# Attention softmax normalisation: reciprocals spread by ScalarE and transposed on TensorE, with the norms step issued ahead of the second pair's value product

A Trainium2 kernel in raw Bass, reviewed for correctness before it was run.

## The reference

~~~python
import jax, jax.numpy as jnp
from jax import lax
import numpy as np
D_MODEL = 1024
BATCH = 1
SEQ = 512
DEPTH = 2
GRID_W = 64
CTX_LEN = 256
HEAD_DIM = 64
ROPE_BASE = 10000.0
EPS = 1e-6
NEG = -1e30
A_Q_HEADS = D_MODEL // (2 * HEAD_DIM)
A_KV_HEADS = 2
WINDOW = 128
BLOCK = 128
B_DV = 128
B_DK = 64
B_HEADS = D_MODEL // (2 * B_DV)
GATE_RANK = 16
GATE_TAU = 16.0
GLA_CHUNK = 64
C_HEADS = D_MODEL // HEAD_DIM
NA_ROWS = 8
NA_COLS = 16
NA_QCOLS = 16
NA_KCOLS = 32
D_FF = -(-8 * D_MODEL // (3 * 256)) * 256
A_Q = A_Q_HEADS * HEAD_DIM
A_KV = A_KV_HEADS * HEAD_DIM
B_QK = B_HEADS * B_DK
B_V = B_HEADS * B_DV
AB_SIZES = (A_Q, A_KV, A_KV, B_QK, B_QK, B_V, B_V, GATE_RANK, GATE_RANK)
AB_SPLITS = [int(s) for s in np.cumsum(AB_SIZES)[:-1]]
AB_IN = int(sum(AB_SIZES))
AB_OUT = A_Q + B_V
N_EVEN = (DEPTH + 1) // 2
N_ODD = DEPTH // 2
kernel_name = "hybrid_window_gla_natten_dit_block"
def rms_norm(x, g):
    xf = x.astype(jnp.float32)
    y = xf * lax.rsqrt(jnp.mean(xf * xf, axis=-1, keepdims=True) + EPS)
    return (y * g.astype(jnp.float32)).astype(x.dtype)
def to_heads(t, n):
    b, s, _ = t.shape
    return t.reshape(b, s, n, -1).transpose(0, 2, 1, 3)
def from_heads(t):
    b, n, s, d = t.shape
    return t.transpose(0, 2, 1, 3).reshape(b, s, n * d)
def axial_angles(T):
    nf = HEAD_DIM // 4
    inv = ROPE_BASE ** (-jnp.arange(nf, dtype=jnp.float32) / nf)
    t = jnp.arange(T)
    row = (t // GRID_W).astype(jnp.float32)
    col = (t % GRID_W).astype(jnp.float32)
    return row[:, None] * inv[None, :], col[:, None] * inv[None, :]
def rope_2d(t, ang_r, ang_c):
    half = t.shape[-1] // 2
    def rot(u, ang):
        u1, u2 = jnp.split(u, 2, axis=-1)
        cos = jnp.cos(ang).astype(u.dtype)
        sin = jnp.sin(ang).astype(u.dtype)
        return jnp.concatenate([u1 * cos - u2 * sin, u2 * cos + u1 * sin], axis=-1)
    return jnp.concatenate([rot(t[..., :half], ang_r), rot(t[..., half:], ang_c)], axis=-1)
def window_attention(q, k, v, qc, kc, vc, sink, need_ctx):
    b, hq, T, dh = q.shape
    hkv = k.shape[1]
    g = hq // hkv
    nb = T // BLOCK
    scale = dh ** -0.5
    qb = q.reshape(b, hkv, g, nb, BLOCK, dh)
    def band(t):
        tp = jnp.pad(t, ((0, 0), (0, 0), (BLOCK, BLOCK), (0, 0))).reshape(b, hkv, nb + 2, BLOCK, dh)
        return jnp.concatenate([tp[:, :, :-2], tp[:, :, 1:-1], tp[:, :, 2:]], axis=3)
    kb, vb = band(k), band(v)
    s_loc = jnp.einsum('bhgnqd,bhnkd->bhgnqk', qb, kb).astype(jnp.float32) * scale
    qpos = jnp.arange(nb)[:, None] * BLOCK + jnp.arange(BLOCK)[None, :]
    kpos = (jnp.arange(nb)[:, None] - 1) * BLOCK + jnp.arange(3 * BLOCK)[None, :]
    valid = ((jnp.abs(qpos[:, :, None] - kpos[:, None, :]) <= WINDOW)
             & (kpos >= 0)[:, None, :] & (kpos < T)[:, None, :])
    s_loc = jnp.where(valid, s_loc, NEG)
    s_ctx = jnp.einsum('bhgnqd,bhld->bhgnql', qb, kc).astype(jnp.float32) * scale
    sink_f = sink.astype(jnp.float32).reshape(1, hkv, g, 1, 1, 1)
    sink_l = jnp.broadcast_to(sink_f, s_loc.shape[:-1] + (1,))
    p = jax.nn.softmax(jnp.concatenate([s_loc, s_ctx, sink_l], axis=-1), axis=-1)
    nk = 3 * BLOCK
    L = kc.shape[2]
    o = (jnp.einsum('bhgnqk,bhnkd->bhgnqd', p[..., :nk].astype(v.dtype), vb)
         + jnp.einsum('bhgnql,bhld->bhgnqd', p[..., nk:nk + L].astype(v.dtype), vc))
    o = o.reshape(b, hq, T, dh)
    oc = None
    if need_ctx:
        qcb = qc.reshape(b, hkv, g, L, dh)
        sc = jnp.einsum('bhgqd,bhkd->bhgqk', qcb, kc).astype(jnp.float32) * scale
        sink_c = jnp.broadcast_to(sink.astype(jnp.float32).reshape(1, hkv, g, 1, 1), sc.shape[:-1] + (1,))
        pc = jax.nn.softmax(jnp.concatenate([sc, sink_c], axis=-1), axis=-1)
        oc = jnp.einsum('bhgqk,bhkd->bhgqd', pc[..., :L].astype(vc.dtype), vc).reshape(b, hq, L, dh)
    return o, oc
def gla_chunked(q, k, v, log_a, s0):
    b, h, T, dk = q.shape
    dv = v.shape[-1]
    n = T // GLA_CHUNK
    r = lambda t: t.reshape(b, h, n, GLA_CHUNK, t.shape[-1])
    q, k, v, la = r(q), r(k), r(v), r(log_a)
    cum = jnp.cumsum(la, axis=3)
    cum_last = cum[:, :, :, -1:, :]
    qg = q * jnp.exp(cum)
    kg = k * jnp.exp(-cum)
    kd = k * jnp.exp(cum_last - cum)
    causal = jnp.tril(jnp.ones((GLA_CHUNK, GLA_CHUNK), dtype=bool))
    att = jnp.where(causal, jnp.einsum('bhncd,bhnsd->bhncs', qg, kg), 0.0)
    o = jnp.einsum('bhncs,bhnsv->bhncv', att, v)
    ds = jnp.einsum('bhncd,bhncv->bhndv', kd, v)
    decay = jnp.exp(cum_last[:, :, :, 0, :])
    def step(s, inp):
        dcy, d = inp
        return dcy[..., None] * s + d, s
    s_fin, s_in = lax.scan(step, s0, (jnp.moveaxis(decay, 2, 0), jnp.moveaxis(ds, 2, 0)))
    s_in = jnp.moveaxis(s_in, 0, 2)
    o = o + jnp.einsum('bhncd,bhndv->bhncv', qg, s_in)
    return o.reshape(b, h, T, dv), s_fin
def gla_final_state(k, v, log_a):
    cum = jnp.cumsum(log_a, axis=2)
    kd = k * jnp.exp(cum[:, :, -1:, :] - cum)
    return jnp.einsum('bhtd,bhtv->bhdv', kd, v)
def bidir_gla(q, k, v, lf, lb, qc, kc, vc, lfc, lbc, need_ctx):
    flip = lambda t: t[:, :, ::-1]
    b, h, _, dk = q.shape
    dv = v.shape[-1]
    oc = None
    if need_ctx:
        zero = jnp.zeros((b, h, dk, dv), jnp.float32)
        oc_f, sc_f = gla_chunked(qc, kc, vc, lfc, zero)
        oc_b, sc_b = gla_chunked(flip(qc), flip(kc), flip(vc), flip(lbc), zero)
        oc = oc_f + flip(oc_b)
    else:
        sc_f = gla_final_state(kc, vc, lfc)
        sc_b = gla_final_state(flip(kc), flip(vc), flip(lbc))
    o_f, _ = gla_chunked(q, k, v, lf, sc_f)
    o_b, _ = gla_chunked(flip(q), flip(k), flip(v), flip(lb), sc_b)
    return o_f + flip(o_b), oc
def parallel_window_gla(hl, hc, w_in, w_out, sink, gf_w, gf_b, gb_w, gb_b, norm_g, ang_r, ang_c, need_ctx):
    def project(h):
        aq, ak, av, bq, bk, bv, bo, rf, rb = jnp.split(h @ w_in, AB_SPLITS, axis=-1)
        log_f = jax.nn.log_sigmoid((rf @ gf_w + gf_b).astype(jnp.float32)) / GATE_TAU
        log_b = jax.nn.log_sigmoid((rb @ gb_w + gb_b).astype(jnp.float32)) / GATE_TAU
        a = (to_heads(aq, A_Q_HEADS), to_heads(ak, A_KV_HEADS), to_heads(av, A_KV_HEADS))
        g = (to_heads(bq, B_HEADS).astype(jnp.float32) * B_DK ** -0.5,
             to_heads(bk, B_HEADS).astype(jnp.float32),
             to_heads(bv, B_HEADS).astype(jnp.float32),
             to_heads(log_f, B_HEADS), to_heads(log_b, B_HEADS))
        return a, g, bo
    (aq, ak, av), (bq, bk, bv, lf, lb), bo = project(hl)
    (aqc, akc, avc), (bqc, bkc, bvc, lfc, lbc), boc = project(hc)
    aq = rope_2d(aq, ang_r, ang_c)
    ak = rope_2d(ak, ang_r, ang_c)
    oa, oac = window_attention(aq, ak, av, aqc, akc, avc, sink, need_ctx)
    ob, obc = bidir_gla(bq, bk, bv, lf, lb, bqc, bkc, bvc, lfc, lbc, need_ctx)
    def gla_out(o, og):
        o = o * lax.rsqrt(jnp.mean(o * o, axis=-1, keepdims=True) + EPS)
        o = o * norm_g.astype(jnp.float32).reshape(B_HEADS, 1, B_DV)
        return from_heads(o).astype(og.dtype) * jax.nn.silu(og)
    yl = jnp.concatenate([from_heads(oa), gla_out(ob, bo)], axis=-1) @ w_out
    yc = None
    if need_ctx:
        yc = jnp.concatenate([from_heads(oac), gla_out(obc, boc)], axis=-1) @ w_out
    return yl, yc
def neighbourhood_attention(q, k, v, kc, vc, rel_bias):
    b, h, T, dh = q.shape
    rows = T // GRID_W
    kh = min(NA_ROWS, rows)
    scale = dh ** -0.5
    n_seg = GRID_W // NA_QCOLS
    kg = k.reshape(b, h, rows, GRID_W, dh)
    vg = v.reshape(b, h, rows, GRID_W, dh)
    qcol = np.arange(GRID_W).reshape(n_seg, NA_QCOLS)
    cs = np.clip(qcol - NA_COLS // 2, 0, GRID_W - NA_COLS)
    seg_start = np.clip(np.arange(n_seg) * NA_QCOLS - NA_COLS // 2, 0, GRID_W - NA_KCOLS)
    keycol = seg_start[:, None] + np.arange(NA_KCOLS)[None, :]
    col_ok = (keycol[:, None, :] >= cs[:, :, None]) & (keycol[:, None, :] < cs[:, :, None] + NA_COLS)
    col_off = np.clip(keycol[:, None, :] - qcol[:, :, None] + NA_COLS - 1, 0, 2 * NA_COLS - 2)
    bias_cols = rel_bias.astype(jnp.float32)[:, :, col_off]
    col_ok = jnp.asarray(col_ok)[:, :, None, :]
    def row_block(args):
        r, q_row = args
        rs = jnp.clip(r - kh // 2, 0, rows - kh)
        k_seg = lax.dynamic_slice_in_dim(kg, rs, kh, axis=2)[:, :, :, keycol]
        v_seg = lax.dynamic_slice_in_dim(vg, rs, kh, axis=2)[:, :, :, keycol]
        q_seg = q_row.reshape(b, h, n_seg, NA_QCOLS, dh)
        s = jnp.einsum('bhjqd,bhrjkd->bhjqrk', q_seg, k_seg).astype(jnp.float32) * scale
        row_off = rs + jnp.arange(kh) - r + NA_ROWS - 1
        bias = bias_cols[:, row_off].transpose(0, 2, 3, 1, 4)
        s = jnp.where(col_ok, s + bias[None], NEG)
        s_loc = s.reshape(b, h, n_seg, NA_QCOLS, kh * NA_KCOLS)
        s_ctx = jnp.einsum('bhjqd,bhld->bhjql', q_seg, kc).astype(jnp.float32) * scale
        p = jax.nn.softmax(jnp.concatenate([s_loc, s_ctx], axis=-1), axis=-1)
        nloc = kh * NA_KCOLS
        p_loc = p[..., :nloc].reshape(b, h, n_seg, NA_QCOLS, kh, NA_KCOLS).astype(v.dtype)
        o = (jnp.einsum('bhjqrk,bhrjkd->bhjqd', p_loc, v_seg)
             + jnp.einsum('bhjql,bhld->bhjqd', p[..., nloc:].astype(vc.dtype), vc))
        return o.reshape(b, h, GRID_W, dh)
    q_rows = jnp.moveaxis(q.reshape(b, h, rows, GRID_W, dh), 2, 0)
    out = lax.map(row_block, (jnp.arange(rows), q_rows))
    return jnp.moveaxis(out, 0, 2).reshape(b, h, T, dh)
def neighbourhood_mixer(hl, hc, w_in, w_out, rel_bias, need_ctx):
    q, k, v = [to_heads(t, C_HEADS) for t in jnp.split(hl @ w_in, 3, axis=-1)]
    qc, kc, vc = [to_heads(t, C_HEADS) for t in jnp.split(hc @ w_in, 3, axis=-1)]
    yl = from_heads(neighbourhood_attention(q, k, v, kc, vc, rel_bias)) @ w_out
    yc = None
    if need_ctx:
        sc = jnp.einsum('bhqd,bhkd->bhqk', qc, kc).astype(jnp.float32) * HEAD_DIM ** -0.5
        pc = jax.nn.softmax(sc, axis=-1).astype(vc.dtype)
        yc = from_heads(jnp.einsum('bhqk,bhkd->bhqd', pc, vc)) @ w_out
    return yl, yc
def swiglu(h, w_in, w_out):
    g, u = jnp.split(h @ w_in, 2, axis=-1)
    return (jax.nn.silu(g) * u) @ w_out
def setup_inputs(seed: int = 0) -> dict:
    key = jax.random.key(seed)
    ks = jax.random.split(key, 24)
    f32 = jnp.float32
    nrm = lambda k, shape, fan_in: jax.random.normal(k, shape, f32) * fan_in ** -0.5
    gain = lambda k, shape: 1.0 + 0.02 * jax.random.normal(k, shape, f32)
    return {
        "x": jax.random.normal(ks[0], (BATCH, SEQ, D_MODEL), f32),
        "c": jax.random.normal(ks[1], (BATCH, D_MODEL), f32),
        "ctx": jax.random.normal(ks[2], (BATCH, CTX_LEN, D_MODEL), f32),
        "c_ctx": jax.random.normal(ks[3], (D_MODEL,), f32),
        "w_mod": 0.5 * nrm(ks[4], (DEPTH, D_MODEL, 6 * D_MODEL), D_MODEL),
        "b_mod": 0.02 * jax.random.normal(ks[5], (DEPTH, 6 * D_MODEL), f32),
        "g_mix_pre": gain(ks[6], (DEPTH, D_MODEL)),
        "g_mix_post": gain(ks[7], (DEPTH, D_MODEL)),
        "g_ffn_pre": gain(ks[8], (DEPTH, D_MODEL)),
        "g_ffn_post": gain(ks[9], (DEPTH, D_MODEL)),
        "w_ffn_in": nrm(ks[10], (DEPTH, D_MODEL, 2 * D_FF), D_MODEL),
        "w_ffn_out": nrm(ks[11], (DEPTH, D_FF, D_MODEL), D_FF),
        "ab_w_in": nrm(ks[12], (N_EVEN, D_MODEL, AB_IN), D_MODEL),
        "ab_w_out": nrm(ks[13], (N_EVEN, AB_OUT, D_MODEL), AB_OUT),
        "a_sink": jax.random.normal(ks[14], (N_EVEN, A_Q_HEADS), f32),
        "gla_gate_f_w": nrm(ks[15], (N_EVEN, GATE_RANK, B_QK), GATE_RANK),
        "gla_gate_f_b": 0.1 * jax.random.normal(ks[16], (N_EVEN, B_QK), f32),
        "gla_gate_b_w": nrm(ks[17], (N_EVEN, GATE_RANK, B_QK), GATE_RANK),
        "gla_gate_b_b": 0.1 * jax.random.normal(ks[18], (N_EVEN, B_QK), f32),
        "gla_norm_g": gain(ks[19], (N_EVEN, B_V)),
        "na_w_in": nrm(ks[20], (N_ODD, D_MODEL, 3 * D_MODEL), D_MODEL),
        "na_w_out": nrm(ks[21], (N_ODD, D_MODEL, D_MODEL), D_MODEL),
        "na_rel_bias": 0.1 * jax.random.normal(ks[22], (N_ODD, C_HEADS, 2 * NA_ROWS - 1, 2 * NA_COLS - 1), f32),
    }
def reference(x, c, ctx, c_ctx, w_mod, b_mod, g_mix_pre, g_mix_post, g_ffn_pre, g_ffn_post,
              w_ffn_in, w_ffn_out, ab_w_in, ab_w_out, a_sink, gla_gate_f_w, gla_gate_f_b,
              gla_gate_b_w, gla_gate_b_b, gla_norm_g, na_w_in, na_w_out, na_rel_bias):
    T = x.shape[1]
    ang_r, ang_c = axial_angles(T)
    xl, xc = x, ctx
    for i in range(DEPTH):
        need_ctx = i < DEPTH - 1
        ml = (jax.nn.silu(c) @ w_mod[i] + b_mod[i])[:, None, :]
        mc = jax.nn.silu(c_ctx) @ w_mod[i] + b_mod[i]
        sh1, sc1, gt1, sh2, sc2, gt2 = jnp.split(ml, 6, axis=-1)
        csh1, csc1, cgt1, csh2, csc2, cgt2 = jnp.split(mc, 6, axis=-1)
        hl = rms_norm(xl, g_mix_pre[i]) * (1.0 + sc1) + sh1
        hc = rms_norm(xc, g_mix_pre[i]) * (1.0 + csc1) + csh1
        if i % 2 == 0:
            j = i // 2
            yl, yc = parallel_window_gla(hl, hc, ab_w_in[j], ab_w_out[j], a_sink[j],
                                         gla_gate_f_w[j], gla_gate_f_b[j], gla_gate_b_w[j], gla_gate_b_b[j],
                                         gla_norm_g[j], ang_r, ang_c, need_ctx)
        else:
            j = i // 2
            yl, yc = neighbourhood_mixer(hl, hc, na_w_in[j], na_w_out[j], na_rel_bias[j], need_ctx)
        xl = xl + gt1 * rms_norm(yl, g_mix_post[i])
        fl = swiglu(rms_norm(xl, g_ffn_pre[i]) * (1.0 + sc2) + sh2, w_ffn_in[i], w_ffn_out[i])
        xl = xl + gt2 * rms_norm(fl, g_ffn_post[i])
        if need_ctx:
            xc = xc + cgt1 * rms_norm(yc, g_mix_post[i])
            fc = swiglu(rms_norm(xc, g_ffn_pre[i]) * (1.0 + csc2) + csh2, w_ffn_in[i], w_ffn_out[i])
            xc = xc + cgt2 * rms_norm(fc, g_ffn_post[i])
    return xl
_drawn_inputs = setup_inputs
def setup_inputs(seed=0):
    import zlib
    import numpy as np
    out = dict(_drawn_inputs(seed))
    spreads = {}
    factors = {'g_mix_pre': 4.401,
     'g_mix_post': 7.03,
     'g_ffn_pre': 5.18,
     'g_ffn_post': 7.042,
     'a_sink': 64.0,
     'gla_gate_f_b': 5.285,
     'gla_gate_b_b': 6.475,
     'gla_norm_g': 8.0,
     'na_rel_bias': 8.0}
    for name, (base, spread) in spreads.items():
        noise = np.random.default_rng([zlib.crc32(name.encode()), seed]).standard_normal(out[name].shape)
        drawn = base * np.exp(spread * noise) if base else spread * noise
        out[name] = __import__('jax').numpy.asarray(drawn.astype(out[name].dtype))
    for name, factor in factors.items():
        out[name] = (out[name] * factor).astype(out[name].dtype)
    return out
~~~

## The kernel before

This version passed the check below.

Parts that the change does not touch are left out, as marked.

~~~python
from contextlib import ExitStack
import numpy as np
import concourse.bass as bass
from concourse import mybir
F32, F32R, BF16 = mybir.dt.float32, mybir.dt.float32r, mybir.dt.bfloat16
ALU, ACT = mybir.AluOpType, mybir.ActivationFunctionType
AX = mybir.AxisListType.X
P = 128
D = 1024
KT = D // P
SEQ, CTX = 512, 256
LT, CT = SEQ // P, CTX // P
NT = LT + CT
TOK = SEQ + CTX
DFF = 2816
FT = DFF // P
FH = FT // 2
AQ, AKV, BQK, BV, RANK = 512, 128, 256, 512, 16
C_AQ, C_AK, C_AV = 0, AQ, AQ + AKV
C_BQ = C_AV + AKV
C_BK = C_BQ + BQK
C_BV = C_BK + BQK
C_BO = C_BV + BV
AB_IN = C_BO + BV + 2 * RANK
CH = 64
GRID = 64
EPS = 1e-6
NEG = -1e30
SCALE = 0.125
RAW, RING = 3, 3
BIAS_ROW = 31
BIAS_HEAD = 15 * BIAS_ROW
BIAS_PAD = 16
BIAS_RUN = 7 * BIAS_ROW + 48
L_TILES, C_TILES = list(range(LT)), list(range(LT, NT))
UNIT = 1024
VR = AKV + 2 * RANK
# ... lines 38 to 123 left out
MOD_RING, MOD_HOLD = 8, 4
MOD_LATE = 5 * KT
MOD_SPARE = MOD_RING + 4
# ... lines 127 to 144 left out
GLA_TILES = [4, 5, 0, 3, 1, 2]
GATE_BANK = [6, 5, 4, 7]
# ... lines 147 to 183 left out
def build(nc, a, out):
# ... lines 185 to 201 left out
    with ExitStack() as ctx:
        def sb(name, shape, dt=F32, scope=ctx):
            return scope.enter_context(nc.sbuf_tensor(name, shape, dt))
# ... lines 205 to 221 left out
        gate_rows = nc.dram_tensor("gate_rows", (4, 2, D), F32).ap()
# ... lines 223 to 241 left out
        rowsum = sb("rowsum", [P, 2, 4])
        sm = sb("sm", [P, 2, 4, 4])
        raw_max = sb("raw_max", [P, 2, 2])
        ssq_pre, ms_pre, rs_pre = (sb(n, [P, 24]) for n in ("ssq_pre", "ms_pre", "rs_pre"))
# ... lines 246 to 298 left out
        PS = ctx.enter_context(nc.psum_tensor("ps", [P, 8, 512], F32))
        def ps(bank, lo, hi, p0=0, p1=P):
            return PS[p0:p1].rearrange("p b n -> p (b n)")[:, bank * 512 + lo:bank * 512 + hi]
        def sem(name):
            return ctx.enter_context(nc.semaphore(name))
        landed = [sem(f"w_landed{i}") for i in range(RAW)]
        mod_landed = [sem(f"mod_landed{i}") for i in range(MOD_SPARE + MOD_HOLD)]
        (consts_in, par_in, x_in, gw_zero, gw_in, rel_in, stored) = map(sem, (
            "consts_in", "par_in", "x_in", "gw_zero", "gw_in", "rel_in", "stored"))
        gl_min, gl_av, r_out, r_turned, r_in, rope_in = map(sem, ("gl_min", "gl_av", "r_out", "r_turned", "r_in", "rope_in"))
        ident_in, masks_done, c_zero = sem("ident_in"), sem("masks_done"), sem("c_zero")
        w_lo_dve, mod_used, pre_half = sem("w_lo_dve"), sem("mod_used"), sem("pre_half")
        mod_acc, mod_summed, mod_half = sem("mod_acc"), sem("mod_summed"), sem("mod_half")
        (w_hi_done, w_lo_done, w_used, tm_done) = map(sem, ("w_hi_done", "w_lo_done", "w_used", "tm_done"))
        (small_done, par_turned, par_done, c_done) = map(sem, ("small_done", "par_turned", "par_done", "c_done"))
        (mod_copied, mod_turned, mod_done, mod_der) = map(sem, ("mod_copied", "mod_turned", "mod_done", "mod_der"))
        (gate_turned, gate_copied, gate_out, gate_in) = map(sem, ("gate_turned", "gate_copied", "gate_out", "gate_in"))
        (ctx_in, x_hi, x_full, x_lo) = map(sem, ("ctx_in", "x_hi", "x_full", "x_lo"))
        (pre_ssq, pre_ms, pre_rs, pre_xs, pre_tr, pre_full, pre_hi, pre_lo) = map(sem, (
            "pre_ssq", "pre_ms", "pre_rs", "pre_xs", "pre_tr", "pre_full", "pre_hi", "pre_lo"))
        (post_y, post_ssq, post_ms, post_rs, post_n, post_x) = map(sem, (
            "post_y", "post_ssq", "post_ms", "post_rs", "post_n", "post_x"))
        (v_act, v_dve, fe_act, fe_dve, rope_m, rope_done, bo_done, fe1_act) = map(sem, (
            "v_act", "v_dve", "fe_act", "fe_dve", "rope_m", "rope_done", "bo_done", "fe1_act"))
        (ff_silu, ff_full, ff_hi, ff_lo, half_done) = map(sem, ("ff_silu", "ff_full", "ff_hi", "ff_lo", "half_done"))
        at_b, v_mixed, gl_ways = sem("at_b"), sem("v_mixed"), sem("gl_ways")
        (at_sa, at_sb, at_r, at_m, at_p, at_ta, at_tb, at_t5, at_ea, at_eb, at_e5, at_o) = map(sem, (
            "at_sa", "at_sb", "at_r", "at_m", "at_p", "at_ta", "at_tb", "at_t5", "at_ea", "at_eb", "at_e5", "at_o"))
        (at_shift, at_sink, at_den, at_rinv, at_rr, at_rc, at_on, at_hi, at_lo) = map(sem, (
            "at_shift", "at_sink", "at_den", "at_rinv", "at_rr", "at_rc", "at_on", "at_hi", "at_lo"))
        (gl_z, gl_abs, gl_exp, gl_ln, gl_la, gl_cum, gl_eq, gl_ek, gl_dec, gl_q, gl_k, gl_kt, gl_ktc) = map(sem, (
            "gl_z", "gl_abs", "gl_exp", "gl_ln", "gl_la", "gl_cum", "gl_eq", "gl_ek", "gl_dec", "gl_q", "gl_k",
            "gl_kt", "gl_ktc"))
        (gl_ds, gl_u, gl_s, gl_att, gl_msk, gl_o, gl_ssq, gl_ms, gl_rs, gl_on, gl_f, gl_full, gl_hi, gl_lo) = map(
            sem, ("gl_ds", "gl_u", "gl_s", "gl_att", "gl_msk", "gl_o", "gl_ssq", "gl_ms", "gl_rs", "gl_on", "gl_f",
                  "gl_full", "gl_hi", "gl_lo"))
        TM = [("v0", 6), ("out0L", 4), ("out0C", 2), (("fo0L", 0), 4), (("fo0L", 1), 4), ("fo0C", 2), ("v1L", 4),
              ("v1C", 2), ("out1L", 4), (("fo1L", 0), 4), (("fo1L", 1), 4)]
        tm_base, n = {}, 0
        for name, tiles in TM:
            tm_base[name] = (n, tiles)
            n += tiles - 1
        PRE = {"mix0": 0, "ffn0L": 6, "ffn0C": 10, "mix1": 12, "ffn1L": 18}
        POST = {"out0L": 0, "out0C": 4, "fo0L": 6, "fo0C": 10, "out1L": 12, "fo1L": 16}
        FI = {("fi0L", 0): 0, ("fi0L", 1): FH, "fi0C": 2 * FH, ("fi1L", 0): 4 * FH, ("fi1L", 1): 5 * FH}
        PAIRS = {0: attention_pairs(0), 1: attention_pairs(1)}
        PAIR0 = {0: 0, 1: len(PAIRS[0])}
        CHUNK0 = {0: 0, 1: len(PAIRS[0]) // 2}
        ALL_CHUNKS = CHUNK0[1] + len(PAIRS[1]) // 2
        f_order = [8, 9, 10, 11, 0, 1, 2, 3, 4, 5, 6, 7]
# ... lines 349 to 359 left out
        def gate_load(eng, j):
# ... lines 361 to 367 left out
            rows, n = gate_rows[j], 2 if j < 2 else 1
            eng.dma_start(gate_b[:, 0:n], bass.AP(rows.tensor, rows.offset, [[0, P], [D, n], [1, D]]))\
                .then_inc(gate_in, 16)
        def mod_slot(m):
# ... lines 372 to 376 left out
        def mod_place(m):
            n = mod_slot(m)
            if n >= MOD_SPARE:
                return mod_raw[:, n - MOD_SPARE, :] if n < MOD_SPARE + MOD_HOLD - 1 else full[:].rearrange("p k n -> p (k n)")
            return mod_early[:, n, :] if n < MOD_RING else \
                (gate_b[:, 1, :], xs[:, 0, :], xs[:, 1, :], full[:].rearrange("p k n -> p (k n)"))[n - MOD_RING]
        def mod_landing(m):
            return mod_landed[mod_slot(m)], 16 * sum(mod_slot(x) == mod_slot(m) for x in range(m + 1))
# ... lines 385 to 429 left out
        def low_part(eng, u):
# ... lines 431 to 434 left out
            eng.tensor_tensor(w_lo[:, u % RING, 0:width], w_raw[:, u % RAW, 0:width],
                              w_hi[:, u % RING, 0:width].bitcast(F32), ALU.subtract).then_inc(low_ready(u)[0], 1)
        def bcast(ap, n):
            return bass.AP(ap.tensor, ap.offset, [list(x) for x in ap.ap] + [[0, n]])
        def group_out(layer, t, g, f):
            if layer == 0:
# ... lines 441 to 447 left out
        def full_of(name, i):
            if name == "ffn1L" and i % 2:
                return y_half[:, 0, :].rearrange("p (k n) -> p k n", k=KT)
            return full[:]
        def full_tile(name, t):
            x = full_of(name, t)
# ... lines 454 to 459 left out
        def rel_load(g, part=0):
# ... lines 461 to 463 left out
            first = 2 * BIAS_PAD + 16 * BIAS_HEAD - 1 - (first + BIAS_RUN - 1)
            return rel[p:p + 8, g], bass.AP(a["rel_rev"].tensor, first, [[1, 8], [BIAS_HEAD, 8], [1, BIAS_RUN]])
        gb_after = [0, 6, 12, 16]
        gb_need = {"out0L": 1, "out0C": 1, "fo0L": 2, "fo0C": 2, "out1L": 3, "fo1L": 4}
# ... lines 468 to 471 left out
        def post_place(name, i):
            return x_res[:, LT + i % 2, :] if name in ("out1L", "fo1L") else full[:].rearrange("p k n -> p (k n)")
        def post_add(eng, name, i, t):
            eng.wait_ge(post_n, POST[name] + i + 1)
            eng.tensor_tensor(x_res[:, t, :], x_res[:, t, :], post_place(name, i), ALU.add).then_inc(post_x, 1)
        posts_before = {"mix0": 0, "ffn0L": 4, "ffn0C": 6, "ffn1L": 0}
        PRE_MOD = {"mix0": (0, 0), "ffn0L": (3, 1), "ffn0C": (3, 1), "mix1": (6, 2), "ffn1L": (9, 3)}
        def pre_bank(name, n):
            if name == "ffn1L":
                return 2 * (n - PRE[name])
            return {"mix0": 2, "ffn0L": 0}.get(name, 4) + 2 * (n % 2)
        def tm_bank(name, i):
            return {"out0L": (4, 6, 0, 2), "out0C": (4, 6), "v1C": (4, 6)}.get(
                name, (4, 6, 0, 2) if name[0] in ("fo0L", "fo1L") else (0, 2, 4, 6))[i]
        def free_full(eng, name, i):
            if PRE[name] + i:
                eng.wait_ge(pre_lo, PRE[name] + max(0, i - 1) if name == "ffn1L" else PRE[name] + i)
            n_post = posts_before.get(name, 10 if i < LT else 12)
            if n_post:
                eng.wait_ge(post_x, n_post)
            if name == "ffn1L":
                eng.wait_ge(at_lo, ALL_CHUNKS)
        def s_cols(layer, p):
            return len(window_keys(PAIRS[layer][p][0])) * P if layer == 0 else 4 * P
        def fifths(layer, p):
            return sum(s_cols(0, i) > 4 * P for i in range(p + 1)) if layer == 0 else 0
        def turned_probs(layer, p):
            return prob0_t[p % 2] if layer == 0 else prob1_t[:, p % 2]
        def scores_bank(layer, p, x):
            return 2 * x if layer == 0 else 2 * x + p % 2
        def mixed_out(layer):
            return full[:, 0:2, :].rearrange("p k n -> p (k n)") if layer == 0 else on1[:]
        block = ctx.enter_context(nc.Block())
        @block.sync
        def _(sync):
            sync.dma_start(ident[:], a["k_ident"]).then_inc(ident_in, 16)
            sync.dma_start(par_rows[0:96, 0, :], a["b_mod"].rearrange("l (r n) -> (l r) n", n=P)).then_inc(par_in, 16)
            at = 0
            for name in ("g_mix_pre", "g_mix_post", "g_ffn_pre", "g_ffn_post", "gla_norm_g"):
                src = a[name].rearrange("l (r n) -> (l r) n", n=P)
                n = src.shape[0]
                sync.dma_start(par_rows[at:at + n, 1, :], src).then_inc(par_in, 16)
                at += n
            for src in (a["c"].rearrange("b (r n) -> (b r) n", n=P), a["c_ctx"].rearrange("(r n) -> r n", n=P)):
                sync.dma_start(par_rows[at:at + KT, 1, :], src).then_inc(par_in, 16)
                at += KT
            sync.dma_start(sink[:], a["a_sink"].partition_broadcast(P)).then_inc(par_in, 16)
            for m in range(KT):
                mod_load(sync, m)
            for u, parts in enumerate(units):
                if u in (sp("v0") + 1, sp("v0") + 2):
                    first = KT + 4 * (u - sp("v0") - 1)
                    for m in range(first, first + 4):
                        mod_load(sync, m)
                if u == sp("v0") + RAW:
                    for dst, src in ((mask_in[:, 0:LT * 2 * P], a["k_near"]), (mask_in[:, LT * 2 * P:], a["k_window"]),
                                     (tri[:].rearrange("p a n -> p (a n)"), a["k_tri"])):
                        sync.dma_start(dst, src).then_inc(consts_in, 16)
                if u == sp("v0") + RAW + 2:
# ... lines 531 to 565 left out
        def _(pool):
# ... lines 567 to 633 left out
            for p, (t, g, f) in enumerate(PAIRS[1]):
# ... lines 635 to 638 left out
                for x in range(2):
# ... lines 640 to 642 left out
                    for first, n in near_runs(t):
# ... lines 644 to 648 left out
                        at += CH * n
                    last.then_inc(at_b, 1)
                if p < 4:
                    if p == 0:
                        pool.wait_ge(pre_xs, PRE["mix1"] + NT)
                    pool.wait_ge(v_act, NT + LT)
                    u, rows = (2, 0, 3, 1)[p], slice(0, 64) if p % 2 == 0 else slice(64, P)
                    pool.wait_ge(at_b, 2 * (p + 1))
                    pool.tensor_copy(v_mix[rows, p // 2, :], c_v[rows, u, :]).then_inc(v_mixed, 1)
                    pool.wait_ge(v_mixed, p + 1)
            feed(sp("out1L") + 7)
            for i in range(3):
# ... lines 661 to 673 left out
        def _(act):
# ... lines 675 to 681 left out
            def feed(s):
                while fed[0] <= min(s, n_units - 1):
# ... lines 684 to 688 left out
                    act.activation(w_hi[:, u % RING, 0:width], w_raw[:, u % RAW, 0:width],
                                   ACT.Copy).then_inc(w_hi_done, 1)
                    fed[0] += 1
            def mod_copy(b):
# ... lines 693 to 696 left out
                if b >= 2:
                    act.wait_ge(mod_turned, b - 1)
                act.activation(row_place(b), ps(mod_bank(b), 0, 256), ACT.Copy).then_inc(mod_copied, 1)
            def pre_square(name, i, tiles, ready):
                n = PRE[name] + i
                act.wait_ge(*ready)
                square(x_res[:, tiles[i], :], ssq_pre[:, n:n + 1], pre_ssq, n + 1)
            def pre_high(name, i, tiles, whole=True):
                n, t = PRE[name] + i, tiles[i]
                lc, (b, j) = int(t >= LT), PRE_MOD[name]
# ... lines 707 to 715 left out
            def pre_round(name, i, tiles):
                n, t = PRE[name] + i, tiles[i]
                act.wait_ge(pre_half, n + 1)
                act.wait_ge(pre_full, n + 1)
                act.activation(tile_of(h_hi, name, t), full_tile(name, t), ACT.Copy).then_inc(pre_hi, 1)
            def post_square(name, i, k_units=None):
                n = POST[name] + i
# ... lines 723 to 729 left out
            def gate_store(j):
                act.wait_ge(gate_turned, j + 1)
                act.wait_ge(gl_msk, NT)
                if j:
                    act.wait_ge(gate_out, 16 * j)
                act.activation(tri[0:2 * KT, 0, :], ps(GATE_BANK[j], 0, P, 0, 2 * KT), ACT.Copy).then_inc(gate_copied, 1)
                act.wait_ge(gate_copied, j + 1)
                act.dma_start(gate_rows[j].rearrange("v (k p) -> (v k) p", p=P), tri[0:2 * KT, 0, :])\
                    .then_inc(gate_out, 16)
            def ffn_in(name, n_js, width, hooks=None, in_front=None):
                s, f0 = sp(name), FI[name]
                for j in range(n_js):
# ... lines 742 to 751 left out
                    act.wait_ge(ff_full, f + 1)
                    act.activation(hid_hi[:, j * width:(j + 1) * width], hid_f[:, f % 2, 0:width], ACT.Copy)\
                        .then_inc(ff_hi, 1)
                    feed(s + 2 * j + RING + 1)
                    if hooks and j in hooks:
                        hooks[j]()
                    for m in late_loads.get((name, j), ()):
                        mod_load(act, m)
            def attention(layer, meanwhile):
                pairs, q0, c0 = PAIRS[layer], PAIR0[layer], CHUNK0[layer]
                prob = (prob0, prob1)[layer]
                def evacuate(p):
                    m = min(s_cols(layer, p), 4 * P)
                    act.wait_ge(at_ta, q0 + p + 1)
                    if p >= 2:
                        act.wait_ge(at_o, 2 * (q0 + p - 1))
                    act.activation(turned_probs(layer, p)[:, 0, 0:m], ps(4, 0, m), ACT.Copy).then_inc(at_ea, 1)
                    if s_cols(layer, p) > m:
                        act.wait_ge(at_t5, fifths(layer, p))
                        act.activation(turned_probs(layer, p)[:, :, m:m + P],
                                       ps(4, 0, 2 * P).rearrange("p (x n) -> p x n", x=2), ACT.Copy).then_inc(at_e5, 1)
                def softmax(p):
                    n, c = s_cols(layer, p), c0 + p // 2
                    act.wait_ge(at_m, q0 + p + 1)
                    for x in range(2):
                        head = 2 * (p % 2) + x
                        act.activation(prob[:, p % 2, x, 0:n], prob[:, p % 2, x, 0:n], ACT.Exp,
                                       bias=negm[:, c % 2, head:head + 1], scale=SCALE if layer == 0 else 1.0,
                                       accum_out=rowsum[:, c % 2, head:head + 1]).then_inc(at_p, 1)
                def inverse_rows(c):
                    act.wait_ge(at_rr, 4 * (c0 + c + 1))
                    if c0 + c:
                        act.wait_ge(at_lo, c0 + c)
                    act.activation(mixed_out(layer), ps(6 + (c0 + c) % 2, 2 * P, 4 * P), ACT.Copy).then_inc(at_rc, 1)
                def high(c):
                    t, g, f = pairs[2 * c]
                    src = mixed_out(layer).rearrange("p (f n) -> p f n", f=2)
                    act.wait_ge(at_on, c0 + c + 1)
                    if layer == 0:
                        act.activation(h_hi[:, f:f + 2, t * P:(t + 1) * P], src, ACT.Copy).then_inc(at_hi, 1)
                        return
                    for i in range(2):
                        dst, order = group_out(layer, t, g, f + i)
                        last = act.activation(dst(h_hi), order(src[:, i]), ACT.Copy)
                    last.then_inc(at_hi, 1)
                n_pairs = len(pairs)
                for p in range(n_pairs + 3):
                    if 1 <= p <= n_pairs:
                        evacuate(p - 1)
                    if p % 2 == 0 and p >= 4:
                        inverse_rows(p // 2 - 2)
                    if p < n_pairs:
                        softmax(p)
                    if p == 0:
                        meanwhile()
                    if p % 2 == 1 and p < n_pairs and layer == 0:
                        c = c0 + p // 2
                        act.wait_ge(at_shift, c + 1)
                        act.activation(sm[:, c % 2, 1, :], sm[:, c % 2, 0, :], ACT.Exp).then_inc(at_sink, 1)
                    if p % 2 == 0 and p >= 4:
                        high(p // 2 - 2)
            act.dma_start(x_res[:, 0:LT, :], a["x"][0].rearrange("(t p) d -> p t d", p=P)).then_inc(x_in, 16)
            act.dma_start(x_res[:, LT:NT, :], a["ctx"][0].rearrange("(t p) d -> p t d", p=P)).then_inc(ctx_in, 16)
            act.wait_ge(gw_zero, 1)
            act.dma_start(gw[0:RANK, 0:BQK], a["gla_gate_f_w"][0]).then_inc(gw_in, 16)
            act.dma_start(gw[RANK:2 * RANK, BQK:], a["gla_gate_b_w"][0]).then_inc(gw_in, 16)
            act.dma_start(gw[2 * RANK:, 0:BQK], a["gla_gate_f_b"]).then_inc(gw_in, 16)
            act.dma_start(gw[2 * RANK:, BQK:], a["gla_gate_b_b"]).then_inc(gw_in, 16)
            act.wait_ge(par_done, 1)
            act.wait_ge(c_zero, 1)
            act.activation(c_pad[:, :, 0:2], par_col[:, 68:84].rearrange("p (v k) -> p k v", v=2), ACT.Silu)\
                .then_inc(c_done, 1)
            def take_turned(i):
                act.wait_ge(pre_tr, i + 1)
                act.activation(x_t[:, 0:4, i * P:(i + 1) * P],
                               ps(pre_bank("mix0", i), 0, 4 * P).rearrange("p (k n) -> p k n", k=4),
                               ACT.Copy).then_inc(pre_half, 1)
            for i in range(NT):
                pre_square("mix0", i, range(NT), (x_in, 16) if i < LT else (ctx_in, 16))
# ... lines 831 to 852 left out
            for t in range(NT):
                act.wait_ge(*(tm_done, t + 1) if t < NT - 1 else (w_used, sp("v0") + KT // 2))
                act.activation(b_v[:, t, :], ps(t, 0, BV), ACT.Copy).then_inc(v_act, 1)
            mod_copy(2)
            def in0_unit(i):
                act.wait_ge(w_used, sp("in0") + i + 1)
                lat, con = ps(2 * (i % 2), 0, SEQ), ps(2 * (i % 2) + 1, 0, CTX)
                if i >= 8:
                    dst = a_k if i == 8 else a_q[:, i - 9]
                    act.activation(dst[:, SEQ:], con, ACT.Copy).then_inc(fe_act, 1)
                    return
                if i < 2:
                    dst, fn, scale = b_k[:, i], ACT.Copy, 1.0
                    if i == 0:
                        act.wait_ge(masks_done, 1)
                elif i < 4:
                    dst, fn, scale = b_q[:, i - 2], ACT.Copy, SCALE
                else:
                    dst, fn, scale = b_o[:, i - 4], ACT.Silu, 1.0
# ... lines 872 to 955 left out
            for i in range(16):
# ... lines 957 to 965 left out
                if i < KT:
                    act.activation(c_q[:, i, :], ps(bank, 0, SEQ), ACT.Copy, scale=SCALE).then_inc(fe1_act, 1)
                    if i == 4:
                        for t in C_TILES:
# ... lines 970 to 972 left out
                else:
                    act.activation(c_k[:, i - KT, 0:SEQ], ps(bank, 0, SEQ), ACT.Copy)
                    act.activation(c_k[:, i - KT, SEQ:], ps(bank + 1, 0, CTX), ACT.Copy).then_inc(fe1_act, 1)
            def layer1_values(name, tiles):
                for i, t in enumerate(tiles):
                    wait_tm(act, name, i, KT)
                    act.activation(c_v[:, t, :], ps(tm_bank(name, i), 0, D), ACT.Copy).then_inc(v_act, 1)
                feed(sp(name) + KT + RING - 1)
            feed(sp("v1C") + 1)
# ... lines 982 to 1010 left out
        def _(dve):
# ... lines 1012 to 1124 left out
            def attention(layer):
                pairs, q0, c0 = PAIRS[layer], PAIR0[layer], CHUNK0[layer]
                prob = (prob0, prob1)[layer]
                def maximum(p):
# ... lines 1129 to 1135 left out
                    for x in range(2):
# ... lines 1137 to 1139 left out
                        else:
                            dve.wait_ge(at_b, 2 * p + x + 1)
                            added = bias_m[:, 2 * P * x:2 * P * x + n]
                        dve.tensor_tensor_reduce(prob[:, s, x, 0:n], ps(scores_bank(layer, p, x), 0, n), added, 1.0,
# ... lines 1144 to 1168 left out
                def inverse(c):
# ... lines 1170 to 1172 left out
                    if layer == 0:
                        dve.wait_ge(at_sink, c + 1)
                        dve.tensor_tensor(sm[:, c % 2, 2, :], den, sm[:, c % 2, 1, :], ALU.add).then_inc(at_den, 1)
                        dve.wait_ge(at_den, c + 1)
                        den = sm[:, c % 2, 2, :]
                    dve.reciprocal(sm[:, n % 2, 3, :], den).then_inc(at_rinv, 1)
                def normalize(c):
                    bank = 6 + (c0 + c) % 2
                    dve.wait_ge(at_o, 2 * (q0 + 2 * c + 2))
                    dve.wait_ge(at_rc, c0 + c + 1)
                    dve.tensor_tensor(mixed_out(layer), ps(bank, 0, 2 * P), mixed_out(layer),
                                      ALU.mult).then_inc(at_on, 1)
                def low(c):
                    t, g, f = pairs[2 * c]
                    src = mixed_out(layer).rearrange("p (f n) -> p f n", f=2)
                    dve.wait_ge(at_hi, c0 + c + 1)
                    if layer == 0:
                        cols = slice(t * P, (t + 1) * P)
# ... lines 1191 to 1309 left out
            def gla_state(i):
# ... lines 1311 to 1322 left out
                for d, chunk in enumerate((f_order[i], b_order[i])):
                    dve.tensor_tensor(state[:, i, 2 * d:2 * d + 2], state[:, i, 2 * d:2 * d + 2],
                                      bcast(decay[:, 2 * d:2 * d + 2, chunk], P), ALU.mult).then_inc(gl_s, 1)
            def gla_mask(t):
                dve.wait_ge(gl_att, t + 1)
                if t:
                    dve.wait_ge(gl_av, t)
                for b in range(2):
                    for d in range(2):
                        m = tri[:, d]
                        m = bass.AP(m.tensor, m.offset, [list(m.ap[0]), [0, 2], [1, P]])
                        last = dve.tensor_tensor(
                            att_m[:, d].rearrange("p (a b n) -> p b a n", a=2, b=2)[:, b],
                            ps(4 + b, 256 * d, 256 * d + 256).rearrange("p (h n) -> p h n", h=2), m, ALU.mult)
                last.then_inc(gl_ways, 1)
                dve.wait_ge(gl_ways, t + 1)
                dve.tensor_tensor(att_m[:, 0], att_m[:, 0], att_m[:, 1], ALU.add).then_inc(gl_msk, 1)
            def gla_norm(t):
# ... lines 1341 to 1477 left out
        def _(pe):
# ... lines 1479 to 1488 left out
            def product3(s, sta, mov, outs, first, last, done=None):
# ... lines 1490 to 1493 left out
                return mm
            def fm_unit(s, outs, done=True, middle=None):
                split_ready(s)
                w = {"hi": w_hi[:, s % RING], "lo": w_lo[:, s % RING]}
# ... lines 1498 to 1592 left out
            def gate_turn(j):
# ... lines 1594 to 1596 left out
                pe.matmul(ps(bank, 0, P, 0, 2 * KT), gate_col[:, j].rearrange("p v k -> p (v k)"), ident[:],
                          start=True, stop=True).then_inc(gate_turned, 1)
                read_by((bank,), (gate_copied, j + 1))
            def ffn_in(name, n_js, col0, width, hooks=None, halves=None):
# ... lines 1601 to 1628 left out
            def attention(layer, start):
                pairs, q0, c0 = PAIRS[layer], PAIR0[layer], CHUNK0[layer]
                prob = (prob0, prob1)[layer]
                def scores(p):
# ... lines 1633 to 1639 left out
                    for i in range(len(runs[0])):
                        for x in range(2):
# ... lines 1642 to 1647 left out
                            mm = pe.matmul(ps(scores_bank(layer, p, x), at, at + width), q, kk[:, col:col + width],
                                           start=at % 512 == 0, stop=i == len(runs[x]) - 1, skip_group_check=True)
                            if i == len(runs[x]) - 1:
                                mm.then_inc((at_sa, at_sb)[x], 1)
# ... lines 1652 to 1659 left out
                def turns(p):
                    n = s_cols(layer, p) // P
                    for x in range(2):
                        pe.wait_ge(at_p, 2 * (q0 + p) + x + 1)
                        claim(4 + x)
                        for j in range(min(n, 4)):
                            mm = pe.transpose(ps(4 + x, j * P, (j + 1) * P), probs(p, x, j), ident[:])
                        (mm.then_inc(at_ta, 1) if x == 0 else mm.then_inc(at_tb, 1))
                    read_by((4,), (at_ea, q0 + p + 1))
                    read_by((5,), (at_eb, q0 + p + 1))
                    if n > 4:
                        claim(4)
                        for x in range(2):
                            mm = pe.transpose(ps(4, x * P, (x + 1) * P), probs(p, x, 4), ident[:])
                        mm.then_inc(at_t5, 1)
                        read_by((4,), (at_e5, fifths(layer, p)))
                def value_tile(p, x, j):
# ... lines 1677 to 1681 left out
                    if j == 1 and 0 < t < LT - 1:
                        return v_mix[:, t - 1, cols]
                    return c_v[:, t if j == 0 else {0: 1, LT - 1: LT - 2}[t] if j == 1 else LT + j - 2, cols]
                def values(p):
                    t, g, f = pairs[p]
                    bank, at = 6 + (c0 + p // 2) % 2, P * (p % 2)
                    if p % 2 == 0:
                        claim(bank)
                    if layer == 1 and g == 0 and f == 0 and 0 < t < LT - 1:
                        pe.wait_ge(v_mixed, 2 * t)
                    pe.wait_ge(at_ea, q0 + p + 1)
                    pe.wait_ge(at_eb, q0 + p + 1)
                    if fifths(layer, p):
                        pe.wait_ge(at_e5, fifths(layer, p))
                    n = s_cols(layer, p) // P
                    for j in range(n):
                        for x in range(2):
                            mm = pe.matmul(ps(bank, at, at + P, 64 * x, 64 * x + 64), value_tile(p, x, j),
                                           turned_probs(layer, p)[:, x, j * P:(j + 1) * P], start=j == 0,
                                           stop=j == n - 1, skip_group_check=True)
                            if j == n - 1:
                                mm.then_inc(at_o, 1)
                def norms(c):
                    bank = 6 + (c0 + c) % 2
                    pe.wait_ge(at_rinv, c0 + c + 1)
                    for i in range(2):
                        for x in range(2):
                            r = sm[:, (c0 + c) % 2, 3, 2 * i + x:2 * i + x + 1]
                            mm = pe.matmul(ps(bank, (2 + i) * P, (3 + i) * P, 64 * x, 64 * x + 64),
                                           bass.AP(r.tensor, r.offset, [list(r.ap[0]), [0, 64]]), ident[:],
                                           start=True, stop=True, skip_group_check=True)
                            mm.then_inc(at_rr, 1)
                    read_by((bank,), (at_on, c0 + c + 1))
                n_pairs = len(pairs)
                for p in range(n_pairs + 2):
                    if p == 0:
                        start(lambda: scores(0))
                    elif p < n_pairs:
                        scores(p)
                    if 1 <= p <= n_pairs:
                        turns(p - 1)
                    if p >= 2:
                        values(p - 2)
                        if p % 2 == 1:
                            norms(p // 2 - 1)
            pe.wait_ge(par_in, 16 * 9)
            pe.wait_ge(ident_in, 16)
            pe.transpose(ps(6, 0, 96), par_rows[0:96, 0, :], ident[0:96, 0:96]).then_inc(par_turned, 1)
            pe.transpose(ps(7, 0, 84), par_rows[0:84, 1, :], ident[0:84, 0:84]).then_inc(par_turned, 1)
            read_by((6, 7), (par_done, 1))
            pe.wait_ge(c_done, 1)
            def keep_busy(bank, n):
                for _ in range(n):
                    pe.matmul(ps(bank, 0, 256), ident[:], x_res[:, 0, 0:256], start=True, stop=True, skip_group_check=True)
            for m in range(KT):
                modulation_rows([m])
                if 1 <= m <= NT:
                    pre_turn("mix0", [m - 1])
            claim(7)
            keep_busy(7, 3)
            modulation_columns(0)
            keep_busy(7, 8)
            def v0_part(k, unit, at, width, first, done, place):
                pe.wait_ge(*(x_lo, k + 1) if k < KT - 1 else (pre_lo, NT))
                split_ready(unit)
                w = {"hi": w_hi[:, unit % RING], "lo": w_lo[:, unit % RING]}
                for t in range(NT):
                    if first and k == 0:
                        claim(t)
                    for x, y in (("hi", "hi"), ("hi", "lo"), ("lo", "hi")):
                        mm = pe.matmul(place(t), h_act(x, k, t), w[y][:, at:at + width],
                                       start=k == 0 and (x, y) == ("hi", "hi") and (first or t in (0, 3)),
                                       stop=k == KT - 1 and x == "lo", skip_group_check=True)
                    if first and k == KT - 1 and t < NT - 1:
                        mm.then_inc(tm_done, 1)
                if done:
                    mm.then_inc(w_used, 1)
            for k in range(KT):
                v0_part(k, sp("v0") + k // 2, BV * (k % 2), BV, True, k % 2 == 1, lambda t: ps(t, 0, BV))
                if k < 2:
                    modulation_rows(range(KT + 4 * k, KT + 4 * k + 4))
# ... lines 1763 to 1774 left out
            for t in range(NT):
                mm = pe.matmul(ps(*(6, t * P, (t + 1) * P) if t < LT else (2, (t - LT) * P, (t - LT + 1) * P), 0, 32),
                               r_tok[:, t, :], ident[:], start=True, stop=True)
            mm.then_inc(r_turned, 1)
            read_by((2, 6), (r_in, 1))
            def gla_z(n):
                bank, t = 4 + n % 2, GLA_TILES[n]
                claim(bank)
                if n == 0:
                    pe.wait_ge(gw_in, 64)
                    pe.wait_ge(r_in, 1)
                pe.matmul(ps(bank, 0, 512), r_t[:, t * P:(t + 1) * P], gw[:], start=True, stop=True).then_inc(gl_z, 1)
                read_by((bank,), (gl_abs, n + 1))
            def gla_cum(n):
# ... lines 1789 to 1791 left out
                for m in range(4):
                    mm = pe.matmul(ps(bank, m * P, (m + 1) * P), la[:, n, m * P:(m + 1) * P], tri[:, m // 2],
                                   start=True, stop=True)
                mm.then_inc(gl_cum, 1)
                read_by((bank,), (gl_ek, n + 1))
            def gla_keys(n):
# ... lines 1798 to 1800 left out
                for m in range(4):
                    mm = pe.transpose(ps(bank, m * P, (m + 1) * P), kg[:, m, t * P:(t + 1) * P], ident[:])
                mm.then_inc(gl_kt, 1)
                read_by((bank,), (gl_ktc, n + 1))
            def gla_change(i):
# ... lines 1806 to 1808 left out
                for hh in range(2):
                    for m in range(4):
# ... lines 1811 to 1814 left out
                        mm = pe.matmul(ps(bank, (m % 2) * P, (m % 2 + 1) * P, 64 * hh, 64 * hh + 64),
                                       kg_t[rows, t, m * P + 64 * hh:m * P + 64 * hh + 64],
                                       b_v[rows, t, head * P:(head + 1) * P], start=True, stop=True)
                mm.then_inc(gl_ds, 1)
                read_by((4 + i % 2, 6 + i % 2), (gl_u, i + 1))
# ... lines 1820 to 1959 left out
INPUTS = ["x", "c", "ctx", "c_ctx", "w_mod", "b_mod", "g_mix_pre", "g_mix_post", "g_ffn_pre", "g_ffn_post", "w_ffn_in",
          "w_ffn_out", "ab_w_in", "ab_w_out", "a_sink", "gla_gate_f_w", "gla_gate_f_b", "gla_gate_b_w",
          "gla_gate_b_b", "gla_norm_g", "na_w_in", "na_w_out"]
def kernel(**inputs):
# ... lines 1964 to 1969 left out
    handles = {name: nc.dram_tensor(f"in_{name}", v.shape, mybir.dt.from_np(v.dtype), kind="ExternalInput").ap()
               for name, v in arrays.items()}
    out = nc.dram_tensor("out_y", (1, SEQ, D), F32, kind="ExternalOutput").ap()
# ... lines 1973 to 1976 left out
~~~

## The change

The change cuts TensorE work in the normalisation of each attention chunk. Four matmuls that spread the per-query reciprocals over 64 partitions per head are replaced by one ScalarE copy, which widens the four reciprocals to 256 columns in spare SBUF, and two 128x128 transposes into the upper half of the value bank. A new semaphore, `at_wide`, hands the widened rows to TensorE, and `at_rr` now counts once per chunk. The transposes are issued before the second pair's value product, so the reciprocal rows are ready early.

~~~diff
--- before.py
+++ after.py
@@ -320,9 +320,9 @@
             "post_y", "post_ssq", "post_ms", "post_rs", "post_n", "post_x"))
         (v_act, v_dve, fe_act, fe_dve, rope_m, rope_done, bo_done, fe1_act) = map(sem, (
             "v_act", "v_dve", "fe_act", "fe_dve", "rope_m", "rope_done", "bo_done", "fe1_act"))
         (ff_silu, ff_full, ff_hi, ff_lo, half_done) = map(sem, ("ff_silu", "ff_full", "ff_hi", "ff_lo", "half_done"))
-        at_b, v_mixed, gl_ways = sem("at_b"), sem("v_mixed"), sem("gl_ways")
+        at_b, v_mixed, gl_ways, at_wide = sem("at_b"), sem("v_mixed"), sem("gl_ways"), sem("at_wide")
         (at_sa, at_sb, at_r, at_m, at_p, at_ta, at_tb, at_t5, at_ea, at_eb, at_e5, at_o) = map(sem, (
             "at_sa", "at_sb", "at_r", "at_m", "at_p", "at_ta", "at_tb", "at_t5", "at_ea", "at_eb", "at_e5", "at_o"))
         (at_shift, at_sink, at_den, at_rinv, at_rr, at_rc, at_on, at_hi, at_lo) = map(sem, (
             "at_shift", "at_sink", "at_den", "at_rinv", "at_rr", "at_rc", "at_on", "at_hi", "at_lo"))
@@ -498,8 +498,10 @@
         def turned_probs(layer, p):
             return prob0_t[p % 2] if layer == 0 else prob1_t[:, p % 2]
         def scores_bank(layer, p, x):
             return 2 * x if layer == 0 else 2 * x + p % 2
+        def inverse_wide(layer):
+            return full[:, 2:4, :].rearrange("p k n -> p (k n)") if layer == 0 else tri[:].rearrange("p a n -> p (a n)")
         def mixed_out(layer):
             return full[:, 0:2, :].rearrange("p k n -> p (k n)") if layer == 0 else on1[:]
         block = ctx.enter_context(nc.Block())
         @block.sync
@@ -778,12 +780,16 @@
                         act.activation(prob[:, p % 2, x, 0:n], prob[:, p % 2, x, 0:n], ACT.Exp,
                                        bias=negm[:, c % 2, head:head + 1], scale=SCALE if layer == 0 else 1.0,
                                        accum_out=rowsum[:, c % 2, head:head + 1]).then_inc(at_p, 1)
                 def inverse_rows(c):
-                    act.wait_ge(at_rr, 4 * (c0 + c + 1))
+                    act.wait_ge(at_rr, c0 + c + 1)
                     if c0 + c:
                         act.wait_ge(at_lo, c0 + c)
                     act.activation(mixed_out(layer), ps(6 + (c0 + c) % 2, 2 * P, 4 * P), ACT.Copy).then_inc(at_rc, 1)
+                def widen(c):
+                    act.wait_ge(at_rinv, c0 + c + 1)
+                    act.activation(inverse_wide(layer).rearrange("p (h n) -> p h n", h=4),
+                                   bcast(sm[:, (c0 + c) % 2, 3, :], 64), ACT.Copy).then_inc(at_wide, 1)
                 def high(c):
                     t, g, f = pairs[2 * c]
                     src = mixed_out(layer).rearrange("p (f n) -> p f n", f=2)
                     act.wait_ge(at_on, c0 + c + 1)
@@ -801,8 +807,10 @@
                     if p % 2 == 0 and p >= 4:
                         inverse_rows(p // 2 - 2)
                     if p < n_pairs:
                         softmax(p)
+                    if p % 2 == 0 and 2 <= p <= n_pairs:
+                        widen(p // 2 - 1)
                     if p == 0:
                         meanwhile()
                     if p % 2 == 1 and p < n_pairs and layer == 0:
                         c = c0 + p // 2
@@ -1702,16 +1710,13 @@
                             if j == n - 1:
                                 mm.then_inc(at_o, 1)
                 def norms(c):
                     bank = 6 + (c0 + c) % 2
-                    pe.wait_ge(at_rinv, c0 + c + 1)
+                    pe.wait_ge(at_wide, c0 + c + 1)
                     for i in range(2):
-                        for x in range(2):
-                            r = sm[:, (c0 + c) % 2, 3, 2 * i + x:2 * i + x + 1]
-                            mm = pe.matmul(ps(bank, (2 + i) * P, (3 + i) * P, 64 * x, 64 * x + 64),
-                                           bass.AP(r.tensor, r.offset, [list(r.ap[0]), [0, 64]]), ident[:],
-                                           start=True, stop=True, skip_group_check=True)
-                            mm.then_inc(at_rr, 1)
+                        mm = pe.transpose(ps(bank, (2 + i) * P, (3 + i) * P), inverse_wide(layer)[:, i * P:(i + 1) * P],
+                                          ident[:])
+                    mm.then_inc(at_rr, 1)
                     read_by((bank,), (at_on, c0 + c + 1))
                 n_pairs = len(pairs)
                 for p in range(n_pairs + 2):
                     if p == 0:
@@ -1720,11 +1725,11 @@
                         scores(p)
                     if 1 <= p <= n_pairs:
                         turns(p - 1)
                     if p >= 2:
-                        values(p - 2)
                         if p % 2 == 1:
                             norms(p // 2 - 1)
+                        values(p - 2)
             pe.wait_ge(par_in, 16 * 9)
             pe.wait_ge(ident_in, 16)
             pe.transpose(ps(6, 0, 96), par_rows[0:96, 0, :], ident[0:96, 0:96]).then_inc(par_turned, 1)
             pe.transpose(ps(7, 0, 84), par_rows[0:84, 1, :], ident[0:84, 0:84]).then_inc(par_turned, 1)
~~~

## The check

The check is the build for the chip, then a run in the instruction-level simulator with its race detector on. The run must end, and the outputs must be finite and agree with the reference within bounds. The ways it can end:

A. it passes
B. a data race: two accesses to the same memory (SBUF, PSUM or DRAM) that nothing orders, a PSUM bank conflict among them
C. a semaphore race: a wait that different increments can meet, or an increment or clear that is not ordered with a wait and can change what the wait sees
D. deadlock or hang: instructions wait on each other for ever, whether the build finds the cycle, the simulator stops, or the run times out
E. NaN or inf turns up in an output or on the way
F. wrong values: finite, but they differ from the reference by more than the check allows
G. a read of memory that was never written or still holds another tile's data, or an access out of bounds
H. the build refuses the kernel: no space, an operand or instruction that the hardware rules do not allow, or a check of the builder such as low-precision accumulation
I. the chip stops the program with an error

## The review, before the run

**Layout.** `bcast(sm[:, (c0 + c) % 2, 3, :], 64)` has shape [128, 4, 64], so head `2i+x` fills columns `(2i+x)*64` onward. Transposing block `i` puts that head on output partitions `64x..64x+63` of columns `(2+i)*P`. This matches the old four matmuls. The values are copied and transposed in fp32, so the numerics should hold.

**Counts.** `widen` runs at even `p` from 2 to `n_pairs`, once per chunk, and `norms(c)` waits for `at_wide` `c0 + c + 1`. Only the last transpose increments `at_rr`, and `inverse_rows` waits for `c0 + c + 1`. These agree across both layers.

**Reuse of `inverse_wide`.** `widen(c+1)` is in ACT trip `2c+4`. `inverse_rows(c)` comes earlier in that trip and waits for `at_rr`, so both transposes have read the buffer. This is safe.

**Reuse of `sm`.** The read by `widen(c)` leads through `at_wide`, `at_rr` and `at_rc` to DVE's `normalize(c)`. That is the old chain with one more link.

**Written bits.** The transposes fall between two closed value groups. The second pair's `start=j == 0` clears bits in the bank, not the transposed data. This is safe.

**Bank 6/7 between TensorE and ScalarE.** This place deserves the least trust. Before the change, `norms(c)` followed `values(2c+1)`, so `at_rr` also meant that every write to the bank was over. Now `at_rr` fires first, and `values(2c+1)` then writes columns 128..255 of the same bank, on all partitions. `inverse_rows(c)` reads columns 256..511 of it. The Trainium skill's PSUM page says two engines must not be in one bank and quadrant at once, even at different columns.

- Middle chunks: `inverse_rows(c)` is in ACT trip `2c+4`, after `evacuate(2c+3)`. That waits for `at_ta` from `turns(2c+3)`, which TensorE issues in trip `2c+4`, after `values(2c+1)` in trip `2c+3`. The order survives by accident of the loop.
- Last chunk: with `n = n_pairs` and `c = n/2 - 1`, TensorE runs `norms(c)` and then `values(n-1)` in trip `n+1`. ACT calls `inverse_rows(c)` in trip `n+2`. `if 1 <= p <= n_pairs: evacuate(p - 1)` is false in trips `n+1` and `n+2`, so no later `at_ta` is waited for.
- The remaining waits are `at_rr`, now early, and `at_lo` at `c0 + c`. The latter covers only the previous chunk, whose `normalize` needs `at_o` up to `values(n-3)`. Nothing orders the ACT read against `values(n-1)`.
- If layer 0 has 24 pairs (six tiles, four head pairs each), its last chunk is 11, in bank 7. If layer 1 has 32, its last chunk is 27, again bank 7.
- Overlap in time is also likely. Layer 1 issues eight value matmuls after the transposes, while ACT needs only `at_rr` and one earlier `low`.

`normalize` still waits for `at_o` of both pairs, so DVE is safe. The next `claim(bank)` is held by `at_on`, which is also safe.

**Deadlock.** `norms(c)` before `values(2c+1)` is harmless: what precedes `widen(c)` on ACT needs value products only up to pair `2c-1`. One doubt remains. `widen(c)` precedes `high(c-1)` in the same ACT trip. If DVE placed `low(c-1)` before `inverse(c)`, there would be a cycle. That loop is not shown, but the natural place for `inverse(c)` is earlier.

**Borrowed buffers.** `full[:, 2:4]` sits beside the `full[:, 0:2]` that layer 0 attention already owned. `tri` in layer 1 is also the staging buffer of `gate_store`, whose DMA reads it. If `gate_store(3)` comes before layer 1 attention, `widen` does not wait for `gate_out`, which would be a second unordered pair. Its position is not shown.

**Builder rules.** The transposes have fp32 operands and output and 128x128 shapes. Omitting `skip_group_check` matches `turns`.

Chances: A 13%, B 72%, C 1%, D 8%, E 1%, F 2%, G 1%, H 2%, I 0%.

Forecast: B

## The result

The version failed with a data race.

~~~text
PsumBankConflict: PSUM bank conflict (core 0): Activation READ(ps) and the earlier PE WRITE(ps) both use PSUM bank 7, partitions 0-31, and nothing orders them: the earlier instruction is PE instruction #1929 and engine Activation is only synchronized with PE instructions through #1926. Two engines may not access one 2048-byte PSUM bank within the same 32-partition quadrant at the same time, reads included and whether or not their bytes overlap (here partitions 0-63 on PE and 0-127 on Activation): the bank is one single-ported RAM per partition and the hardware does not arbitrate. On trn2 the NEFF runs to completion and NRT reports TRAINIUM_NC_ERROR_TYPE_PSUM_COLLISION (NRT_EXEC_COMPLETED_WITH_ERR, code 1004), a colliding read can return corrupted data and a colliding Activation or DVE write is mostly dropped; measured for every pairing of a PE write, an Activation read or write and a DVE read or write in one block, clean across quadrants and across banks. Order the two with a semaphore wait, or put them on different banks. (neuron-cc's scheduler fences such pairs, in a pass concourse does not run; Tile serializes the accesses to each PSUM bank.)
Prior Instruction I-9644 :  PE Matmult out=[dt.float32@ps_set+3712:[[4096, 64], [1, 128]]] in=[dt.float32@xs_set+128:[[2048, 128], [1, 128]], dt.float32@a_v_set+640:[[768, 128], [1, 64]]] start_tensor_calc=False stop_tensor_calc=True tile_size=(128, 64) tile_position=(0, 0)  update:S[at_o]++1
Current Instruction I-2604 : ACT Activation wait:S[at_lo]>=11 out=[dt.float32@full_set:[[1024, 128], [1, 256]]] in=[dt.float32@ps_set+3840:[[4096, 128], [1, 256]], 0, 1, 0] func=ActivationFunctionType.Copy  update:S[at_rc]++1
~~~

## The repair

A later version passed the same check. Against the failing version:

~~~diff
--- before.py
+++ after.py
@@ -776,18 +776,19 @@
                     n, c = s_cols(layer, p), c0 + p // 2
                     act.wait_ge(at_m, q0 + p + 1)
                     for x in range(2):
                         head = 2 * (p % 2) + x
                         act.activation(prob[:, p % 2, x, 0:n], prob[:, p % 2, x, 0:n], ACT.Exp,
                                        bias=negm[:, c % 2, head:head + 1], scale=SCALE if layer == 0 else 1.0,
                                        accum_out=rowsum[:, c % 2, head:head + 1]).then_inc(at_p, 1)
                 def inverse_rows(c):
                     act.wait_ge(at_rr, c0 + c + 1)
+                    act.wait_ge(at_o, 2 * (q0 + 2 * c + 2))
                     if c0 + c:
                         act.wait_ge(at_lo, c0 + c)
                     act.activation(mixed_out(layer), ps(6 + (c0 + c) % 2, 2 * P, 4 * P), ACT.Copy).then_inc(at_rc, 1)
                 def widen(c):
                     act.wait_ge(at_rinv, c0 + c + 1)
                     act.activation(inverse_wide(layer).rearrange("p (h n) -> p h n", h=4),
                                    bcast(sm[:, (c0 + c) % 2, 3, :], 64), ACT.Copy).then_inc(at_wide, 1)
                 def high(c):
                     t, g, f = pairs[2 * c]
~~~

## Why

The cause is the swap in TensorE's attention loop. `norms(p // 2 - 1)` now comes before `values(p - 2)` in odd trips, while the ScalarE reader of the bank still waits on `at_rr` and `at_lo` alone.

Before the change, the increments of `at_rr` followed both value products of the chunk. TensorE completes in program order, so `act.wait_ge(at_rr, ...)` also meant that no write to the chunk's bank was still open. After the change `at_rr` rises on the last transpose. The second pair's `values` then writes columns 128 to 255 of the same bank. `inverse_rows` reads columns 256 to 511. The bytes are disjoint, but the bank and the quadrants are shared.

The message identifies the chunk:

- The ScalarE read starts at 3840 = 7 * 512 + 256, and its output is `full_set`, so it is `inverse_rows` in layer 0. Its `wait:S[at_lo]>=11` gives `c0 + c` = 11, with `c0` = 0.
- The TensorE write starts at 3712 = 7 * 512 + 128, so it belongs to the odd pair, 23. It covers 64 partitions from 0, so `x` is 0. It stops its group and increments `at_o`, so `j == n - 1`.

Chunk 11 is the last one if layer 0 has 24 pairs. The list itself is not printed, but the count fits. TensorE's trip 24 runs `turns(23)` and then `values(22)`. Trip 25 runs `norms(11)` and then `values(23)`.

ScalarE's last `evacuate` is in its trip 24. It waits for `turns(23)`, which precedes `values(23)`. In trip 26, `inverse_rows(11)` waits for `at_rr` 12, which covers `norms(11)` and everything before it, and for `at_lo` 11, which covers chunk 10 and so value products up to pair 21. Nothing covers `values(23)`. This agrees with "only synchronized with PE instructions through #1926" against the write #1929.

Earlier chunks escape. `inverse_rows(c)` runs in trip 2c+4, after `evacuate(2c + 3)`. That waits for `turns(2c + 3)`, issued one TensorE trip after `values(2c + 1)`. At the end of the loop no later `evacuate` exists.

The repair is one line, `act.wait_ge(at_o, 2 * (q0 + 2 * c + 2))`. Each pair increments `at_o` twice. For chunk 11 the value is 48, reached only when the last matmul of pair 23 has completed. The increment rides on the matmul itself, so the wait is a real order and cures the race. The helper serves both layers, so the same tail in layer 1 is covered too. The failing run shows only layer 0's.

The widened copy, `at_wide`, the two transposes and the single increment of `at_rr` are unchanged in the version that passes, so they are not the fault by themselves. Restoring the old order of `values` and `norms` should also remove it, at the price of later transposes (not run).

The evidence does not settle which instruction #1926 is. The last transpose of `norms(11)` fits. It also does not show how often the two accesses would overlap in time.

## On a chip

It can do harm on a chip. The Trainium skill's PSUM page measured a TensorE write against a ScalarE read in one bank and quadrant, disjoint columns included: the run ends with status 1004 and the colliding read mostly returns wrong data, here the reciprocals that scale the attention output. Whether this kernel's two accesses would meet in the same moment was not run.

## The review in hindsight

The review forecast B and named the pair that failed: `inverse_rows` of layer 0's last chunk, 11, in bank 7, against the second pair's value product. The deciding step was to ask what the wait on `at_rr` had meant before the swap, and then to look for another wait that still implied it. Following `evacuate` to the end of the loop separated the middle chunks, which are safe, from the last one, which is not.

It argued overlap in time from layer 1's eight matmuls, while the report came from layer 0. This did not affect the forecast, because the checker asks for order, not for timing. Its two open doubts, the order of `low` and `inverse` on VectorE and the use of `tri` beside `gate_store`, are not borne out: the repair leaves both alone and passes.

## What to carry to other kernels

When an instruction that signals a semaphore is moved earlier on its engine, list every waiter and ask which instructions the old position also covered that now come after the signal. Where a waiter still needs one of them finished, look for a wait that covers it, or make the waiter wait on that instruction's own increment. Check the last trips of a software pipeline separately, since an order borrowed from the next trip's work vanishes there. In PSUM do this by bank and quadrant, because accesses by two engines to disjoint columns of one bank and quadrant can still collide.
